# A change to a kernel

A Trainium2 kernel in Tile for eight cores. Each change is traced through the code before it is run; then its result is given, and at the end why.

## The inputs

From the reference program:

~~~python
D_MODEL = 2048
BATCH = 1
SEQ = 512
DEPTH = 1
CHUNK = 64
Q_BLOCK = 128
N_ATTN_HEADS = 8
ATTN_HEAD_DIM = 64
ATTN_V_DIM = 2 * ATTN_HEAD_DIM
ATTN_WIDTH = N_ATTN_HEADS * ATTN_V_DIM
CONV_WIDTH = D_MODEL - ATTN_WIDTH
CONV_GROUPS = 8
CONV_K = 3
D_FF = (8 * D_MODEL + 3 * 256 - 1) // (3 * 256) * 256
ROPE_THETA = 10000.0
EPS = 1e-6
SUBLN_EPS = 1e-5
QK_COLS = N_ATTN_HEADS * 2 * ATTN_HEAD_DIM
IN_COLS = 2 * QK_COLS + ATTN_WIDTH + 3 * CONV_WIDTH
kernel_name = "hybrid_diffattn_shortconv_block"
_drawn_inputs = setup_float32
def setup_float32(seed: int = 0) -> dict:
    key = jax.random.key(0)
    ks = jax.random.split(key, 16)
    f32 = jnp.float32
    nrm = lambda k, shape, s: jax.random.normal(k, shape, f32) * s
    return {
        "x": jax.random.normal(ks[0], (BATCH, SEQ, D_MODEL), f32),
        "attn_norm_w": 1.0 + nrm(ks[1], (DEPTH, D_MODEL), 0.02),
        "w_in": nrm(ks[2], (DEPTH, D_MODEL, IN_COLS), D_MODEL ** -0.5),
        "q_norm_w": 1.0 + nrm(ks[3], (DEPTH, ATTN_HEAD_DIM), 0.02),
        "k_norm_w": 1.0 + nrm(ks[4], (DEPTH, ATTN_HEAD_DIM), 0.02),
        "lambda_q1": nrm(ks[5], (DEPTH, ATTN_HEAD_DIM), 0.1),
        "lambda_k1": nrm(ks[6], (DEPTH, ATTN_HEAD_DIM), 0.1),
        "lambda_q2": nrm(ks[7], (DEPTH, ATTN_HEAD_DIM), 0.1),
        "lambda_k2": nrm(ks[8], (DEPTH, ATTN_HEAD_DIM), 0.1),
        "subln_w": 1.0 + nrm(ks[9], (DEPTH, ATTN_V_DIM), 0.02),
        "conv_w": nrm(ks[10], (DEPTH, CONV_K, CONV_WIDTH), CONV_K ** -0.5),
        "w_out": nrm(ks[11], (DEPTH, D_MODEL, D_MODEL), D_MODEL ** -0.5),
        "ffn_norm_w": 1.0 + nrm(ks[12], (DEPTH, D_MODEL), 0.02),
        "w_gate": nrm(ks[13], (DEPTH, D_MODEL, D_FF), D_MODEL ** -0.5),
        "w_up": nrm(ks[14], (DEPTH, D_MODEL, D_FF), D_MODEL ** -0.5),
        "w_down": nrm(ks[15], (DEPTH, D_FF, D_MODEL), D_FF ** -0.5),
    }
def setup_float32(seed=0):
    import zlib
    import numpy as np
    out = dict(_drawn_inputs(seed))
    spreads = {}
    factors = {'q_norm_w': 4.83,
     'k_norm_w': 6.155,
     'lambda_q1': 8.0,
     'lambda_k2': 3.214,
     'subln_w': 5.561,
     'ffn_norm_w': 4.991}
    for name, (base, spread) in spreads.items():
        noise = np.random.default_rng([zlib.crc32(name.encode()), seed]).standard_normal(out[name].shape)
        drawn = base * np.exp(spread * noise) if base else spread * noise
        out[name] = __import__('jax').numpy.asarray(drawn.astype(out[name].dtype))
    for name, factor in factors.items():
        out[name] = (out[name] * factor).astype(out[name].dtype)
    return out
def setup_inputs():
    return {k: jnp.asarray(v).astype(jnp.bfloat16) for k, v in setup_float32(0).items()}
~~~

## The kernel

This version passes the check below. Lines that stand in the diff are not repeated here, as marked.

~~~python
import numpy as np
from concourse import mybir
import concourse.bass as bass
from concourse.masks import make_identity
BF = mybir.dt.bfloat16
F16 = mybir.dt.float16
F32 = mybir.dt.float32
ALU = mybir.AluOpType
ACTF = mybir.ActivationFunctionType
AX = mybir.AxisListType
CORES = ("core_a", "core_b", "hbm")
EPS = 1e-6
SUBLN_EPS = 1e-5
LAM_INIT = 0.2
def input_shard_spec():
    return {
        "x": (None, CORES, None),
        "w_out": (None, None, CORES),
        "w_gate": (None, None, CORES),
        "w_up": (None, None, CORES),
        "w_down": (None, None, CORES),
        "ffn_norm_w": (None, CORES),
        "conv_w": (None, None, CORES),
    }
def rope_tables():
    pos = np.arange(512, dtype=np.float32)
    inv = (np.float32(10000.0) ** (-np.arange(0, 64, 2, dtype=np.float32) / np.float32(64))).astype(np.float32)
    ang = pos[:, None] * inv[None, :]
    t = np.concatenate([np.cos(ang), np.sin(ang)], axis=1).astype(np.float32)
    return np.ascontiguousarray(t.reshape(4, 128, 64).transpose(1, 0, 2).reshape(128, 256))
def kernel(tc, ins, outs):
    nc = tc.nc
    with nc.allow_non_contiguous_dma("small vectors and column blocks"), nc.allow_low_precision("half-precision intermediates"):
        build(tc, nc, ins, outs)
def build(tc, nc, ins, outs):
    sy, act, ve, po, pe = nc.sync, nc.scalar, nc.vector, nc.gpsimd, nc.tensor
    GROUPS = [list(range(8))]
    cs_dram = nc.inline_tensor(rope_tables(), name="rope_cs")
    x, w_in = ins["x"][0], ins["w_in"][0]
    def gate(d, on):
        tc.add_manual_dep(d.ins, on.ins.name, mybir.DependencyInfo(mybir.DependencyClass.Sync, mybir.DependencyReason.DATA),
                          reason="keep the DMA queue free for the exchange")
        return d
    def rsqrt(out, tmp, in_, scale, eps):
        act.activation(tmp, in_, ACTF.Ln, scale=scale, bias=eps)
        act.activation(out, tmp, ACTF.Exp, scale=-0.5)
# ... lines 47 to 53 stand in the diff
        wu = kp.tile([128, 16, 704], BF, name="wu")
        wc = kp.tile([128, 16, 128], BF, name="wc")
        ev_h = [kp.tile([128, 8, 528], BF, name=f"ev_h{i}") for i in range(2)]
        ident_b = kp.tile([128, 128], BF, name="ident_b")
        ident_h = kp.tile([128, 128], F16, name="ident_h")
        ident_f = kp.tile([128, 128], F32, name="ident_f")
        ones_f = kp.tile([128, 128], F32, name="ones_f")
        ones_b = kp.tile([128, 1], BF, name="ones_b")
        eps_t = kp.tile([128, 2], F32, name="eps_t")
        mhalf = kp.tile([128, 8], F32, name="mhalf")
        fw = kp.tile([128, 2], BF, name="fw")
        fwf = kp.tile([128, 2], F32, name="fwf")
        h_bf = kp.tile([128, 2, 512], BF, name="h_bf")
        hsend = [kp.tile([128, 528], BF, name=f"hsend{i}") for i in range(2)]
        rB = [kp.tile([128, 256], F32, name=f"rB{i}") for i in range(2)]
        early = tc.sbuf_pool(name="early", bufs=1, side="right")
        with early as ep, tc.sbuf_pool(name="tmp", bufs=2, side="right") as tp:
            ev_x = [ep.tile([128, 4, 8, 64], F16, name=f"ev_x{i}") for i in range(4)]
            ev_mc = [ep.tile([128, 8, 256], BF, name=f"ev_mc{i}") for i in range(2)]
            ev_ma = [ep.tile([128, 8, 256], BF, name=f"ev_ma{i}") for i in range(2)]
            win = ep.tile([128, 16, 6, 128], BF, name="win")
            xin = ep.tile([128, 1024], BF, name="xin")
            xin2 = ep.tile([64, 2048], BF, name="xin2")
            xcol = ep.tile([64, 8, 256], BF, name="xcol")
            cs = ep.tile([128, 4, 64], F32, name="cs")
            nwx = ep.tile([128, 16], BF, name="nwx")
            qkw = ep.tile([128, 4, 64], BF, name="qkw")
            lamin = ep.tile([128, 4, 64], BF, name="lamin")
            subw = ep.tile([128, 1], BF, name="subw")
            cwb = ep.tile([128, 3], BF, name="cwb")
            sy.dma_start(out=xin[:], in_=x.rearrange("s (h c) -> (s h) c", h=2))
            act.dma_start(out=nwx[:].rearrange("p (h j) -> p h j", h=2), in_=ins["attn_norm_w"][0].rearrange("(h p j) -> p h j", h=2, j=8))
            act.preload_act_table_set("natural_log_exp_and_others")
            pid = nc.sync.partition_id()
            wsrc = w_in.rearrange("(h p j) (b c) -> p h j b c", h=2, j=8, b=6)
            def load_win(b, k0, k1):
                h = k0 // 8
                return sy.dma_start(out=win[:, k0:k1, b, :], in_=wsrc[:, h, k0 - 8 * h:k1 - 8 * h, b, bass.ds(pid * 128, 128)])
            for b in range(3):
                load_win(b, 0, 4)
            for b in range(2):
                load_win(b, 4, 8)
            sy.dma_start(out=qkw[:, 0, :], in_=ins["q_norm_w"][0].partition_broadcast(128))
            sy.dma_start(out=qkw[:, 2, :], in_=ins["k_norm_w"][0].partition_broadcast(128))
            sy.dma_start(out=cs[:], in_=cs_dram[:, :].rearrange("p (t c) -> p t c", t=4))
            for i, n in enumerate(("lambda_q1", "lambda_k1", "lambda_q2", "lambda_k2")):
                sy.dma_start(out=lamin[:, i, :], in_=ins[n][0].partition_broadcast(128))
            gsrc = ins["w_gate"][0].rearrange("(k p) c -> p k c", p=128)
            usrc = ins["w_up"][0].rearrange("(k p) c -> p k c", p=128)
            make_identity(nc, ident_b[:])
            po.memset(mhalf[:], -0.5)
            po.memset(eps_t[:, 0:1], EPS)
            po.memset(eps_t[:, 1:2], SUBLN_EPS)
            ve.tensor_copy(ident_f[:], ident_b[:])
            ve.tensor_copy(ident_h[:], ident_b[:])
            ve.memset(ones_f[:], 1.0)
            ve.memset(ones_b[:], 1.0)
            mskA = ep.tile([128, 128], BF, name="mskA")
            mskB = ep.tile([128, 64], BF, name="mskB")
            ve.memset(mskA[:], 0.0)
            for c in range(2):
                ve.memset(mskA[64 * c:64 * c + 1, 0:64], 1.0)
            ve.memset(mskB[:], -1e30)
            pairm = ep.tile([128, 64, 2], BF, name="pairm")
            iv = ident_f[:].rearrange("p (a b) -> p a b", b=2)
            for b in range(2):
                ve.tensor_tensor(out=pairm[:, :, b], in0=iv[:, :, 0], in1=iv[:, :, 1], op=ALU.add)
            lamv = ep.tile([128, 2], F32, name="lamv")
            lprod = ep.tile([128, 2, 64], F32, name="lprod")
            ldot = ep.tile([128, 2], F32, name="ldot")
            lexp = ep.tile([128, 2], F32, name="lexp")
            lv = lamin[:].rearrange("p (a b) d -> p a b d", b=2)
            qkwf = ep.tile([128, 4, 64], F32, name="qkwf")
# ... lines 127 to 147 stand in the diff
                    cc.remote_dma_broadcast_einops(dst[:], src, remote_sem=cc.sems[sem], repeat="R p f -> S p R f")
                    cc.wait_inc(cc.sems[sem], 16, acquire=[dst[:]])
                sqd = ep.tile([128, 1024], BF, name="sqd")
                ssx = ep.tile([128, 2], F32, name="ssx")
                r1 = ep.tile([128, 2], F32, name="r1")
                act.activation(sqd[:, 0:512], xin[:, 0:512], ACTF.Square, accum_out=ssx[:, 0:1])
                ve.tensor_tensor_reduce(out=sqd[:, 512:1024], in0=xin[:, 512:1024], in1=xin[:, 512:1024], scale=1.0, scalar=0.0,
                                        op0=ALU.mult, op1=ALU.add, accum_out=ssx[:, 1:2])
                sps = trp.tile([128, 1], F32, name="tr")
                ssh = ep.tile([128, 4], BF, name="ssh")
                ve.tensor_copy(ssh[:, 0:2], ssx[:])
                ve.tensor_tensor(out=ssh[:, 2:4], in0=ssx[:], in1=ssh[:, 0:2], op=ALU.subtract)
                for i in range(4):
                    pe.matmul(sps[:], lhsT=pairm[:].rearrange("p a b -> p (a b)"), rhs=ssh[:, i:i + 1], start=i == 0, stop=i == 3)
                rsqrt(r1[:, 1:2], r1[:, 0:1], sps[:], 1.0 / 2048, eps_t[:, 0:1])
                xsc = ep.tile([128, 1024], F16, name="xsc")
                ve.tensor_scalar(xsc[:], xin[:], r1[:, 1:2], None, op0=ALU.mult)
                xv = xsc[:].rearrange("s (d k) -> s k d", k=8)
                pst = [trp.tile([128, 4, 64, 2], F16, name="tr") for _ in range(2)]
                for j in range(8):
                    pe.transpose(pst[j // 4][:, j % 4].rearrange("p s h -> p (s h)"), xv[:, j, :], ident_h[:])
                pend = None
# ... lines 170 to 175 stand in the diff
                        gate(w, pend)
                        pend = None
                    if i == 1:
                        pend = gate(load_win(2, 4, 8), w)
                        for b in range(3):
                            load_win(b, 8, 12)
                        sy.dma_start(out=xin2[:], in_=x)
                    elif i == 2:
                        pend = gate(load_win(0, 12, 16), w)
                        for b in range(1, 3):
                            load_win(b, 12, 16)
                        sy.dma_start(out=subw[:], in_=ins["subln_w"][0].rearrange("(p o) -> p o", o=1))
                        sy.dma_start(out=cwb[:], in_=ins["conv_w"][0].rearrange("k c -> c k"))
                        sy.dma_start(out=fw[:], in_=ins["ffn_norm_w"][0].rearrange("(t p) -> p t", t=2))
                    elif i == 3:
                        gate(load_win(4, 0, 8), w)
                        load_win(4, 8, 16)
                        for b in (5, 3):
                            for k0 in (0, 8):
                                load_win(b, k0, k0 + 8)
                        sy.dma_start(out=wout[:], in_=ins["w_out"][0].rearrange("(e p) c -> p e c", p=128))
                    e = ev_x[i]
                    sem = cc.sems[i]
                    cc.remote_dma_broadcast_einops(e[:], xs[:], remote_sem=sem, repeat="R p k s -> S p k R s")
                    cc.wait_inc(sem, 16, acquire=[e[:]])
# ... lines 201 to 213 stand in the diff
                ve.tensor_copy(cw[:], cwb[:])
                ve.tensor_copy(fwf[:], fw[:])
                qkT = ep.tile([128, 2, 512], F16, name="qkT")
                v_sb = ep.tile([128, 4, 128], BF, name="v_sb")
                u_sb = ep.tile([128, 514], F32, name="u_sb")
# ... lines 219 to 355 stand in the diff
                        for k in range(0, 16, 4):
                            for w, src in ((wg, gsrc), (wu, usrc)):
                                d = sy.dma_start(out=w[:, k:k + 4, c0:c1], in_=src[:, k:k + 4, c0:c1])
# ... lines 359 to 391 stand in the diff
            wd = lp.tile([128, 5, 8, 256], BF, name="wd")
            wd5 = lp.tile([128, 4, 256], BF, name="wd5")
            act_sb = [lp.tile([128, 6, 256], BF, name=f"act_sb{h}") for h in range(2)]
            dsrc = ins["w_down"][0].rearrange("(r f) c -> f r c", r=8)
            for j in range(5):
                sy.dma_start(out=wd[:, j], in_=dsrc[j * 128:j * 128 + 128])
            for e in range(2):
                sy.dma_start(out=wd5[e * 64:e * 64 + 64], in_=dsrc[640:704, e::2, :])
            with tc.collective(replica_groups=GROUPS, shared_outs=[t[:] for t in (*ev_a[0], *ev_a[1], *ev_o)], sems=11) as cc:
                def bcast2(dst, src, sem):
                    cc.remote_dma_broadcast_einops(dst[:], src, remote_sem=cc.sems[sem], repeat="R p f -> S p R f")
                    cc.wait_inc(cc.sems[sem], 16, acquire=[dst[:]])
                def gateup(hf):
                    st = tp.tile([128, 4], F32, name="r2")
                    ve.tensor_reduce(out=st[:, 0:2], in_=ev_h[hf][:, :, 512:516].rearrange("p r (a j) -> p j r a", j=2), axis=AX.XY, op=ALU.add)
                    po.tensor_scalar(st[:, 2:4], st[:, 0:2], 1.0 / 2048, EPS, op0=ALU.mult, op1=ALU.add)
                    rr = tp.tile([128, 2], F32, name="rr")
                    po.tensor_tensor(out=rr[:], in0=st[:, 2:4], in1=mhalf[:, 0:2], op=ALU.pow)
                    dg = tp.tile([128, 256], F32, name="dg")
                    for j in range(2):
                        ve.tensor_scalar(dg[:, j * 128:j * 128 + 128], ident_f[:], rr[:, j:j + 1], None, op0=ALU.mult)
                    def mm(w, c0):
                        ps = accp.tile([128, 256], F32, name="acc")
                        for k in range(16):
                            pe.matmul(ps[:], lhsT=w[:, k, c0:c0 + 128], rhs=ev_h[hf][:, k // 2, (k % 2) * 256:(k % 2) * 256 + 256], start=k == 0, stop=k == 15)
                        return ps
                    for j in range(6):
                        n = 128 if j < 5 else 64
                        if j < 5:
                            g = mm(wg, j * 128)
                            u = mm(wu, j * 128)
                            up, ur = u[:], rB[hf][:]
                        else:
                            if hf == 0:
                                po.tensor_copy(wc[:, :, 0:64], wg[:, :, 640:704])
                                po.tensor_copy(wc[:, :, 64:128], wu[:, :, 640:704])
                            g = mm(wc, 0)
                            up, ur = g[64:128, :], rB[hf][64:128, :]
                        if j == 0:
                            pr = trp.tile([128, 256], F32, name="tr")
                            pe.matmul(pr[:], lhsT=ones_f[:], rhs=dg[:], start=True, stop=True)
                            act.copy(rB[hf][:], pr[:])
                        g1 = tp.tile([128, 256], F32, name="g1")
                        ve.tensor_tensor(out=g1[:n], in0=g[:n], in1=rB[hf][:n], op=ALU.mult)
                        sg = tp.tile([128, 256], BF, name="sg")
                        act.activation(sg[:n], g1[:n], ACTF.Silu)
                        u1 = tp.tile([128, 256], BF, name="u1")
                        ve.tensor_tensor(out=u1[:n], in0=up, in1=ur, op=ALU.mult)
                        ve.tensor_tensor(out=act_sb[hf][:n, j, :], in0=sg[:n], in1=u1[:n], op=ALU.mult)
                        if j == 5:
                            ve.tensor_copy(act_sb[hf][64:128, 5, :], act_sb[hf][0:64, 5, :])
                        if j % 2 == 1:
                            gi = j // 2
                            bcast2(ev_a[hf][gi], act_sb[hf][:, j - 1:j + 1, :].rearrange("p a s -> p (a s)"), hf * 3 + gi)
                def down(st):
                    hf, so = st // 2, (st % 2) * 128
                    if st % 2 == 0:
                        last = ev_a[hf][2][:].rearrange("p (e o) f -> p e o f", o=2)
                        po.tensor_copy(last[64:128, :, 0, 256:512], last[64:128, :, 1, 256:512])
                    nh = 2 if st == 3 else 1
                    n = 256 // nh
                    for h in range(nh):
                        cs_ = slice(h * n, h * n + n)
                        ps = accp.tile([128, n], F32, name="acc")
                        first = True
                        for j in range(5):
                            for r in range(8):
                                pe.matmul(ps[:], lhsT=ev_a[hf][j // 2][:, r, (j % 2) * 256 + so:(j % 2) * 256 + so + 128], rhs=wd[:, j, r, cs_], start=first, stop=False)
                                first = False
                        for t in range(2):
                            if h == 0 or t == 1:
                                if nh == 1:
                                    pe.matmul(ps[:, t * 128:t * 128 + 128], lhsT=h_bf[:, t, st * 128:st * 128 + 128], rhs=ident_b[:], start=False, stop=False)
                                elif t == h:
                                    pe.matmul(ps[:], lhsT=h_bf[:, t, st * 128:st * 128 + 128], rhs=ident_b[:], start=False, stop=False)
                        for e in range(4):
                            pe.matmul(ps[:], lhsT=ev_a[hf][2][:, 2 * e, 256 + so:256 + so + 128], rhs=wd5[:, e, cs_], start=False, stop=e == 3)
                        osb = tp.tile([128, n], BF, name=f"osb{nh}")
                        ve.tensor_copy(osb[:], ps[:])
                        dst = ev_o[st + h]
                        bcast2(dst, osb[:], 6 + st + h)
                        sy.dma_start(out=outs[0][0, st * 128:st * 128 + 128, :].rearrange("s (r c) -> s r c", r=8)[:, :, cs_], in_=dst[:])
                gateup(0)
                gateup(1)
                for st in range(4):
                    down(st)
~~~

## The check

Each version is built for the chip and then run in the instruction-level simulator with its race detector on. The run must end, and the outputs must be finite and agree with the reference within bounds. A version can fail by a data race, a semaphore race, a deadlock, NaN or inf, wrong values, a read of memory that it has not written, or a refusal by the build. The simulator fills memory that was never written with NaN and refuses most reads of bytes that still belong to an earlier tile. Tile gives a tile its slot at its first write; tiles of one tag take their slots in the order in which the code first writes them, while other ready work may be reordered; a deadlock over slots is found when the kernel is built.

## Change 1, to the kernel above

~~~diff
--- before.py
+++ after.py
@@ -47,7 +47,7 @@
     keep = tc.sbuf_pool(name="keep", bufs=1)
     with tc.manual_schedule(engines={mybir.EngineType.PE, mybir.EngineType.SP, mybir.EngineType.Pool, mybir.EngineType.DVE, mybir.EngineType.Activation}), keep as kp, \
             tc.psum_pool(name="acc", bufs=4) as accp, \
-            tc.psum_pool(name="scp", bufs=1) as scp, \
+            tc.psum_pool(name="scp", bufs=2) as scp, \
             tc.psum_pool(name="trp", bufs=2) as trp:
         wout = kp.tile([128, 16, 256], BF, name="wout")
         wg = kp.tile([128, 16, 704], BF, name="wg")
@@ -127,21 +127,27 @@
             qksw = ep.tile([128, 4, 2, 32], F32, name="qksw")
             TC = ep.tile([128, 4, 4, 64], F16, name="TC")
             TS = ep.tile([128, 4, 4, 64], F16, name="TS")
-            def rope_consts():
+            def rope_weights():
                 for g in (0, 2):
                     sc = 0.125 if g == 0 else 1.0
                     wsl = qkw[:, g, :].unsqueeze(1).to_broadcast([128, 2, 64])
                     ve.tensor_scalar(qkwf[:, g:g + 2, :], wsl, sc, None, op0=ALU.mult)
                     ve.tensor_scalar(qksw[:, g:g + 2, 0, :], wsl[:, :, 32:64], -sc, None, op0=ALU.mult)
                     ve.tensor_scalar(qksw[:, g:g + 2, 1, :], wsl[:, :, 0:32], sc, None, op0=ALU.mult)
-                for st in range(4):
-                    eng = ve
-                    eng.tensor_tensor(out=TC[:, st].rearrange("p g (h d) -> p (g h) d", h=2),
-                                      in0=cs[:, st, 0:32].unsqueeze(1).to_broadcast([128, 8, 32]),
-                                      in1=qkwf[:].rearrange("p g (h d) -> p (g h) d", h=2), op=ALU.mult)
-                    eng.tensor_tensor(out=TS[:, st].rearrange("p g (h d) -> p (g h) d", h=2),
-                                      in0=cs[:, st, 32:64].unsqueeze(1).to_broadcast([128, 8, 32]),
-                                      in1=qksw[:].rearrange("p g h d -> p (g h) d"), op=ALU.mult)
+            def rope_table(st):
+                ve.tensor_tensor(out=TC[:, st].rearrange("p g (h d) -> p (g h) d", h=2),
+                                 in0=cs[:, st, 0:32].unsqueeze(1).to_broadcast([128, 8, 32]),
+                                 in1=qkwf[:].rearrange("p g (h d) -> p (g h) d", h=2), op=ALU.mult)
+                ve.tensor_tensor(out=TS[:, st].rearrange("p g (h d) -> p (g h) d", h=2),
+                                 in0=cs[:, st, 32:64].unsqueeze(1).to_broadcast([128, 8, 32]),
+                                 in1=qksw[:].rearrange("p g h d -> p (g h) d"), op=ALU.mult)
+            def lam():
+                ve.tensor_tensor(out=lprod[:], in0=lv[:, :, 0, :], in1=lv[:, :, 1, :], op=ALU.mult)
+                ve.tensor_reduce(out=ldot[:], in_=lprod[:], axis=AX.X, op=ALU.add)
+                act.activation(lexp[:], ldot[:], ACTF.Exp)
+                ve.memset(lamv[:, 0:1], 1.0)
+                ve.tensor_tensor(out=lamv[:, 1:2], in0=lexp[:, 1:2], in1=lexp[:, 0:1], op=ALU.subtract)
+                ve.tensor_scalar(lamv[:, 1:2], lamv[:, 1:2], -LAM_INIT, None, op0=ALU.add)
             cc_cm = tc.collective(replica_groups=GROUPS, shared_outs=[t[:] for t in (*ev_x, *ev_mc, *ev_ma, *ev_h, xcol)], sems=11)
             with cc_cm as cc:
                 def bcast(dst, src, sem):
@@ -170,6 +176,12 @@
                 for i in range(4):
                     h, jh = i // 2, i % 2
                     xs = ep.tile([128, 4, 64], F16, name=f"xs{i}")
+                    if i == 2:
+                        rope_weights()
+                        for st in range(4):
+                            rope_table(st)
+                    elif i == 3:
+                        lam()
                     w = ve.tensor_tensor(out=xs[:], in0=pst[jh][:, :, :, h],
                                          in1=nwx[:, 4 * i:4 * i + 4].unsqueeze(2).to_broadcast([128, 4, 64]), op=ALU.mult)
                     if pend is not None:
@@ -201,13 +213,6 @@
                 cc.remote_dma_broadcast_einops(xcol[:], xin2[:], remote_sem=cc.sems[10], rearrange="R s (S c) -> S s R c")
                 cc.wait_inc(cc.sems[10], 16, acquire=[xcol[:]])
                 xT = [ev_x[k // 4][:, k % 4].rearrange("p r s -> p (r s)") for k in range(16)]
-                rope_consts()
-                ve.tensor_tensor(out=lprod[:], in0=lv[:, :, 0, :], in1=lv[:, :, 1, :], op=ALU.mult)
-                ve.tensor_reduce(out=ldot[:], in_=lprod[:], axis=AX.X, op=ALU.add)
-                act.activation(lexp[:], ldot[:], ACTF.Exp)
-                ve.memset(lamv[:, 0:1], 1.0)
-                ve.tensor_tensor(out=lamv[:, 1:2], in0=lexp[:, 1:2], in1=lexp[:, 0:1], op=ALU.subtract)
-                ve.tensor_scalar(lamv[:, 1:2], lamv[:, 1:2], -LAM_INIT, None, op0=ALU.add)
                 subf = ep.tile([128, 1], F32, name="subf")
                 ve.tensor_scalar(subf[:], subw[:], 1.0 - LAM_INIT, None, op0=ALU.mult)
                 cw = ep.tile([128, 3], F32, name="cw")
@@ -219,137 +224,278 @@
                 ve.memset(u_sb[:, 0:2], 0.0)
                 mixc = [ep.tile([128, 256], BF, name=f"mixc{i}") for i in range(2)]
                 mixa = [ep.tile([128, 256], BF, name=f"mixa{i}") for i in range(2)]
+                LAT = {"PE": 0.15, "ACT": 0.15, "DVE": 0.14}
+                free = {"PE": 8.8, "ACT": 8.0, "DVE": 17.5}
                 chains = []
-                clock = [0.0]
+                class Ring:
+                    def __init__(self, n):
+                        self.n, self.rel = n, []
+                    def avail(self):
+                        return 0.0 if len(self.rel) < self.n else self.rel[-self.n]
+                    def take(self):
+                        self.rel.append(None)
+                        return len(self.rel) - 1
+                racc, rsc, rtr = Ring(4), Ring(2), Ring(2)
+                ev = {}
+                def at(*names):
+                    def f():
+                        ts = [ev.get(n) for n in names]
+                        return None if None in ts else max(ts)
+                    return f
+                def spawn(prio, gen):
+                    chains.append([prio, gen, next(gen)])
+                def run():
+                    while chains:
+                        best = None
+                        for c in chains:
+                            eng, dur, ready = c[2][:3]
+                            t = ready() if callable(ready) else ready
+                            if t is None:
+                                continue
+                            for ring in c[2][3:]:
+                                a = ring.avail()
+                                t = None if a is None or t is None else max(t, a)
+                            if t is None:
+                                continue
+                            t = max(t, free[eng])
+                            if best is None or (t, c[0]) < best[0]:
+                                best = ((t, c[0]), c)
+                        (t, _), c = best
+                        eng, dur = c[2][:2]
+                        free[eng] = t + dur
+                        try:
+                            c[2] = c[1].send(t + dur + LAT[eng])
+                        except StopIteration:
+                            chains.remove(c)
+                XRDY = [8.8, 10.8, 15.2, 19.3]
                 def qkv():
-                    A = [accp.tile([128, 384], F32, name="acc") for _ in range(4)]
+                    A = [None] * 4
                     order = [(k, j) for k in range(12) for j in range(4)] + [(k, j) for hf in range(2) for k in range(12, 16) for j in (2 * hf, 2 * hf + 1)]
+                    idx = [0] * 4
                     for k, j in order:
+                        t = yield ("PE", 0.197, XRDY[k // 4], *((racc,) if k == 0 else ()))
+                        if k == 0:
+                            A[j] = accp.tile([128, 384], F32, name="acc")
+                            idx[j] = racc.take()
                         pe.matmul(A[j][:], lhsT=xT[k][:, j * 128:j * 128 + 128], rhs=win[:, k, 0:3, :].rearrange("p b c -> p (b c)"),
                                   start=k == 0, stop=k == 15)
-                        yield 0.2
                         if k == 15:
-                            chains.append([clock[0] + 0.3, attn(j, A[j])])
-                def attn(st, A):
-                    sq = tp.tile([128, 4, 64], F32, name="sq")
+                            spawn(j, attn(j, A[j], idx[j], t))
+                def attn(st, A, ia, tA):
+                    t = yield ("ACT", 0.26, tA)
+                    sq = tp.tile([128, 4, 64], F32, name="sq", bufs=3)
                     act.activation(sq[:].rearrange("p g d -> p (g d)"), A[:, 0:256], ACTF.Square)
-                    ss = tp.tile([128, 4], F32, name="ss")
+                    t = yield ("DVE", 0.34, t)
+                    ss = tp.tile([128, 4], F32, name="ss", bufs=4)
                     ve.tensor_reduce(out=ss[:], in_=sq[:], axis=AX.X, op=ALU.add)
-                    rs = tp.tile([128, 2, 4], F32, name="rs")
-                    rsqrt(rs[:, 1], rs[:, 0], ss[:], 1.0 / 64, eps_t[:, 0:1])
-                    qn = tp.tile([128, 4, 2, 32], F16, name="qn")
+                    rs = tp.tile([128, 2, 4], F32, name="rs", bufs=4)
+                    t = yield ("ACT", 0.19, t)
+                    act.activation(rs[:, 0], ss[:], ACTF.Ln, scale=1.0 / 64, bias=eps_t[:, 0:1])
+                    t = yield ("ACT", 0.1, t)
+                    act.activation(rs[:, 1], rs[:, 0], ACTF.Exp, scale=-0.5)
+                    tq = yield ("DVE", 0.34, t)
+                    qn = tp.tile([128, 4, 2, 32], F16, name="qn", bufs=3)
                     ve.tensor_tensor(out=qn[:].rearrange("p g h d -> p g (h d)"), in0=A[:, 0:256].rearrange("p (g d) -> p g d", g=4),
                                      in1=rs[:, 1].unsqueeze(2).to_broadcast([128, 4, 64]), op=ALU.mult)
-                    act.copy(v_sb[:, st, :], A[:, 256:384])
-                    t1 = tp.tile([128, 256], F16, name="t1")
-                    t2 = tp.tile([128, 4, 2, 32], F16, name="t2")
+                    t1 = tp.tile([128, 256], F16, name="t1", bufs=3)
+                    t2 = tp.tile([128, 4, 2, 32], F16, name="t2", bufs=3)
                     TSv = TS[:, st].rearrange("p g (h d) -> p g h d", h=2)
                     for h in range(2):
+                        t = yield ("DVE", 0.14, tq)
                         ve.tensor_tensor(out=t2[:, :, h, :], in0=qn[:, :, 1 - h, :], in1=TSv[:, :, h, :], op=ALU.mult)
+                    t = yield ("DVE", 0.2, tq)
                     ve.tensor_tensor(out=t1[:], in0=qn[:].rearrange("p g h d -> p (g h d)"), in1=TC[:, st].rearrange("p g d -> p (g d)"), op=ALU.mult)
-                    qk = tp.tile([128, 4, 64], F16, name="qk")
+                    t = yield ("DVE", 0.2, t)
+                    qk = tp.tile([128, 4, 64], F16, name="qk", bufs=3)
                     ve.tensor_tensor(out=qk[:].rearrange("p g d -> p (g d)"), in0=t1[:], in1=t2[:].rearrange("p g h d -> p (g h d)"), op=ALU.add)
-                    yield 2.6 + 1.7 * (st % 2)
+                    tv = yield ("ACT", 0.16, tA)
+                    act.copy(v_sb[:, st, :], A[:, 256:384])
+                    racc.rel[ia] = max(tv, tq)
+                    t = yield ("PE", 0.2, t, rtr)
                     pt = trp.tile([128, 2, 128], F16, name="tr")
+                    ir = rtr.take()
                     for i in range(2):
                         pe.transpose(pt[:, i, :], qk[:, 2 * i:2 * i + 2, :].rearrange("p g d -> p (g d)"), ident_h[:])
+                    t = yield ("ACT", 0.26, t)
                     act.copy(qkT[:, :, st * 128:st * 128 + 128], pt[:])
-                    yield 0.7
+                    rtr.rel[ir] = t
+                    ev["kT", st] = t
                     nk = (st + 1) * 128
-                    S = scp.tile([128, 2, 512], F32, name="S")
+                    kr = at(*[("kT", i) for i in range(st + 1)])
+                    p = tp.tile([128, 2, 512], F16, name="p", bufs=3)
+                    l = tp.tile([128, 2], F32, name="l", bufs=4)
+                    nm = tp.tile([128, 2], F32, name="nm", bufs=4)
+                    def scores(out, c):
+                        pe.matmul(out[:, :nk], lhsT=qkT[c * 64:c * 64 + 64, 0, st * 128:st * 128 + 128], rhs=qkT[c * 64:c * 64 + 64, 1, 0:nk],
+                                  start=True, stop=False)
+                        pe.matmul(out[:, nk - 64:nk], lhsT=mskA[c * 64:c * 64 + 64, :], rhs=mskB[c * 64:c * 64 + 64, :], start=False, stop=True)
+                    if st < 2:
+                        t = yield ("PE", 0.3 + 0.05 * st, kr, rsc)
+                        S = scp.tile([128, 2, 256], F32, name="S")
+                        isc = [rsc.take()]
+                        for c in range(2):
+                            scores(S[:, c], c)
+                        t = yield ("DVE", 0.33 + 0.27 * st, t)
+                        ve.tensor_reduce(out=nm[:], in_=S[:, :, :nk], axis=AX.X, op=ALU.max, negate=True)
+                        Sc, tc_ = [S[:, 0], S[:, 1]], [t, t]
+                    else:
+                        Sc, tc_, isc = [], [], []
+                        for c in range(2):
+                            t = yield ("PE", 0.07 + 0.07 * (st + 1), kr, rsc)
+                            S = scp.tile([128, 512], F32, name="S")
+                            isc.append(rsc.take())
+                            scores(S, c)
+                            Sc.append(S)
+                            tc_.append(t)
+                        for c in range(2):
+                            t = yield ("DVE", 0.1 + 0.13 * (st + 1), tc_[c])
+                            ve.tensor_reduce(out=nm[:, c:c + 1], in_=Sc[c][:, :nk], axis=AX.X, op=ALU.max, negate=True)
+                            tc_[c] = t
                     for c in range(2):
-                        pe.matmul(S[:, c, :nk], lhsT=qkT[c * 64:c * 64 + 64, 0, st * 128:st * 128 + 128], rhs=qkT[c * 64:c * 64 + 64, 1, 0:nk],
-                                  start=True, stop=False)
-                        pe.matmul(S[:, c, nk - 64:nk], lhsT=mskA[c * 64:c * 64 + 64, :], rhs=mskB[c * 64:c * 64 + 64, :], start=False, stop=True)
-                    nm = tp.tile([128, 2], F32, name="nm")
-                    ve.tensor_reduce(out=nm[:], in_=S[:, :, :nk], axis=AX.X, op=ALU.max, negate=True)
-                    p = tp.tile([128, 2, 512], F16, name="p")
-                    l = tp.tile([128, 2], F32, name="l")
-                    for c in range(2):
-                        act.activation(p[:, c, :nk], S[:, c, :nk], ACTF.Exp, bias=nm[:, c:c + 1], accum_out=l[:, c:c + 1])
-                    rl = tp.tile([128, 2], F32, name="rl")
+                        t = yield ("ACT", 0.24 + 0.105 * (st + 1), tc_[c])
+                        act.activation(p[:, c, :nk], Sc[c][:, :nk], ACTF.Exp, bias=nm[:, c:c + 1], accum_out=l[:, c:c + 1])
+                        if st >= 2 or c == 1:
+                            rsc.rel[isc[c if st >= 2 else 0]] = t
+                    rl = tp.tile([128, 2], F32, name="rl", bufs=4)
+                    t = yield ("DVE", 0.08, t)
                     ve.reciprocal(rl[:], l[:])
+                    t = yield ("DVE", 0.07, t)
                     ve.tensor_tensor(out=rl[:], in0=rl[:], in1=lamv[:], op=ALU.mult)
                     dg = [tp.tile([128, 128], F16 if c == 0 else BF, name=f"dg{c}") for c in range(2)]
+                    tr = t
                     for c in range(2):
+                        t = yield ("DVE", 0.16, tr)
                         ve.tensor_scalar(dg[c][:], (ident_h, ident_b)[c][:], rl[:, c:c + 1], None, op0=ALU.mult)
-                    yield 1.6 + 0.6 * (st + 1)
+                    t = yield ("PE", 0.14 * (st + 1), t, rtr)
                     pt = trp.tile([128, 4, 128], F32, name="tr")
+                    ir = rtr.take()
                     for j in range(st + 1):
                         for c in range(2):
                             pe.matmul(pt[:, j, :], lhsT=p[:, c, j * 128:j * 128 + 128], rhs=dg[c][:], start=c == 0, stop=c == 1)
+                    t = yield ("ACT", 0.06 + 0.105 * (st + 1), t)
                     aT = tp.tile([128, 4, 128], BF, name="aT")
                     act.copy(aT[:, :st + 1, :], pt[:, :st + 1, :])
-                    yield 0.6 + 0.1 * st
+                    rtr.rel[ir] = t
+                    t = yield ("PE", 0.07 * (st + 1), t, rtr)
                     o = trp.tile([128, 128], F32, name="tr")
+                    ir = rtr.take()
                     for j in range(st + 1):
                         pe.matmul(o[:], lhsT=aT[:, j, :], rhs=v_sb[:, j, :], start=j == 0, stop=j == st)
+                    t = yield ("ACT", 0.25, t)
                     osq = tp.tile([128, 128], F32, name="osq")
-                    so = tp.tile([128, 4], F32, name="so")
+                    so = tp.tile([128, 4], F32, name="so", bufs=4)
                     act.activation(osq[:], o[:], ACTF.Square, accum_out=so[:, 0:1])
-                    rsqrt(so[:, 2:3], so[:, 1:2], so[:, 0:1], 1.0 / 128, eps_t[:, 1:2])
+                    t = yield ("ACT", 0.19, t)
+                    act.activation(so[:, 1:2], so[:, 0:1], ACTF.Ln, scale=1.0 / 128, bias=eps_t[:, 1:2])
+                    t = yield ("ACT", 0.1, t)
+                    act.activation(so[:, 2:3], so[:, 1:2], ACTF.Exp, scale=-0.5)
+                    t = yield ("DVE", 0.2, t)
                     on = tp.tile([128, 128], BF, name="on")
-                    act.activation(on[:], o[:], ACTF.Copy, scale=so[:, 2:3])
-                    yield 1.3
+                    ve.tensor_scalar(on[:], o[:], so[:, 2:3], None, op0=ALU.mult)
+                    rtr.rel[ir] = t
+                    t = yield ("PE", 0.07, t, rtr)
                     po_ = trp.tile([128, 128], BF, name="tr")
+                    ir = rtr.take()
                     pe.transpose(po_[:], on[:], ident_b[:])
+                    t = yield ("DVE", 0.2, t)
                     ve.tensor_scalar(mixa[st // 2][:, (st % 2) * 128:(st % 2) * 128 + 128], po_[:], subf[:, 0:1], None, op0=ALU.mult)
+                    rtr.rel[ir] = t
+                    ev["a", st] = t
                     if st % 2 == 1:
                         bcast(ev_ma[st // 2], mixa[st // 2][:], 4 + st // 2)
-                def conv():
-                    c_sb = ep.tile([128, 512], F32, name="c_sb")
-                    for b in (4, 5):
-                        ps = accp.tile([128, 512], F32, name="acc")
-                        for k in range(16):
-                            pe.matmul(ps[:], lhsT=win[:, k, b, :], rhs=xT[k], start=k == 0, stop=k == 15)
-                            yield 0.265
-                        if b == 4:
-                            act.copy(c_sb[:], ps[:])
-                    t0 = ep.tile([128, 512], F32, name="t0")
+                        ev["ma", st // 2] = max(t, ev["a", st - 1]) + 2.6
+                c_sb = ep.tile([128, 512], F32, name="c_sb")
+                t0 = ep.tile([128, 512], F32, name="t0")
+                def conv_c(ps, ia, t):
+                    t = yield ("ACT", 0.5, t)
+                    act.copy(c_sb[:], ps[:])
+                    racc.rel[ia] = t
+                    ev["c"] = t
+                def conv_taps(ps, ia, t):
+                    tu = 0.0
                     for hf in range(2):
                         c0 = hf * 256
+                        tt = t0[:, c0:c0 + 256]
+                        tu = yield ("DVE", 0.34, max(t, ev["c"]))
                         ve.tensor_tensor(out=u_sb[:, 2 + c0:258 + c0], in0=ps[:, c0:c0 + 256], in1=c_sb[:, c0:c0 + 256], op=ALU.mult)
-                        tt = t0[:, c0:c0 + 256]
+                        if hf == 1:
+                            racc.rel[ia] = tu
+                        tu = yield ("ACT", 0.4, tu)
                         act.activation(tt, u_sb[:, 2 + c0:258 + c0], ACTF.Copy, scale=cw[:, 2:3])
+                        tu = yield ("DVE", 0.4, tu)
                         ve.scalar_tensor_tensor(out=tt, in0=u_sb[:, 1 + c0:257 + c0], scalar=cw[:, 1:2], in1=tt, op0=ALU.mult, op1=ALU.add)
+                        tu = yield ("DVE", 0.4, tu)
                         ve.scalar_tensor_tensor(out=tt, in0=u_sb[:, c0:256 + c0], scalar=cw[:, 0:1], in1=tt, op0=ALU.mult, op1=ALU.add)
+                        ev["t0", hf] = tu
+                def conv_b(hf, ps, ia, t):
+                    t = yield ("DVE", 0.34, lambda: None if ev.get(("t0", hf)) is None else max(t, ev["t0", hf]))
+                    ve.tensor_tensor(out=mixc[hf][:], in0=ps[:], in1=t0[:, hf * 256:hf * 256 + 256], op=ALU.mult)
+                    racc.rel[ia] = t
+                    bcast(ev_mc[hf], mixc[hf][:], 8 + hf)
+                    ev["mc", hf] = t + 2.6
+                def conv():
+                    for b in (4, 5):
+                        for k in range(16):
+                            t = yield ("PE", 0.265, 22.0, *((racc,) if k == 0 else ()))
+                            if k == 0:
+                                ps = accp.tile([128, 512], F32, name="acc")
+                                ia = racc.take()
+                            pe.matmul(ps[:], lhsT=win[:, k, b, :], rhs=xT[k], start=k == 0, stop=k == 15)
+                        spawn(5, (conv_c if b == 4 else conv_taps)(ps, ia, t))
                     for hf in range(2):
-                        ps = accp.tile([128, 256], F32, name="acc")
                         for k in range(16):
+                            t = yield ("PE", 0.133, 0.0, *((racc,) if k == 0 else ()))
+                            if k == 0:
+                                ps = accp.tile([128, 256], F32, name="acc")
+                                ia = racc.take()
                             pe.matmul(ps[:], lhsT=win[:, k, 3, :], rhs=xT[k][:, hf * 256:hf * 256 + 256], start=k == 0, stop=k == 15)
-                            yield 0.133
-                        ve.tensor_tensor(out=mixc[hf][:], in0=ps[:], in1=t0[:, hf * 256:hf * 256 + 256], op=ALU.mult)
-                        bcast(ev_mc[hf], mixc[hf][:], 8 + hf)
+                        spawn(4, conv_b(hf, ps, ia, t))
                 def outproj(hf):
-                    pss = [accp.tile([128, 256], F32, name="acc") for _ in range(2)]
+                    pss, ia = [None, None], [0, 0]
                     for half in range(2):
                         for t in range(2):
-                            ps = pss[t]
                             for i in range(8):
                                 e = i + 8 if half == 0 else i
                                 rhs = ev_mc[hf][:, i, :] if half == 0 else ev_ma[hf][:, i, :]
-                                pe.matmul(ps[:], lhsT=wout[:, e, t * 128:t * 128 + 128], rhs=rhs, start=half == 0 and i == 0, stop=half == 1 and i == 7)
-                                yield 0.133
+                                first = half == 0 and i == 0
+                                tt = yield ("PE", 0.133, at(("mc", hf)) if half == 0 else at(("ma", hf)), *((racc,) if first else ()))
+                                if first:
+                                    pss[t] = accp.tile([128, 256], F32, name="acc")
+                                    ia[t] = racc.take()
+                                ps = pss[t]
+                                pe.matmul(ps[:], lhsT=wout[:, e, t * 128:t * 128 + 128], rhs=rhs, start=first, stop=half == 1 and i == 7)
                             if half == 0:
+                                yield ("PE", 0.14, 0.0)
                                 for j in range(4):
                                     pe.matmul(ps[:, j * 64:j * 64 + 64], lhsT=xcol[:, 4 * hf + j, t * 128:t * 128 + 128],
                                               rhs=ident_b[0:64, 0:64], start=False, stop=False)
-                    sqs = []
-                    for t in range(2):
-                        ps = pss[t]
-                        sq = tp.tile([128, 256], BF, name="hsq", bufs=4)
-                        act.activation(sq[:], ps[:], ACTF.Square)
-                        sqs.append(sq)
-                        ve.tensor_scalar(hsend[hf][:, t * 256:t * 256 + 256], ps[:], fwf[:, t:t + 1], None, op0=ALU.mult)
-                        act.copy(h_bf[:, t, hf * 256:hf * 256 + 256], ps[:])
-                    sp = trp.tile([128, 2], F32, name="tr")
-                    for j in range(2):
-                        for t in range(2):
-                            pe.matmul(sp[:, j:j + 1], lhsT=sqs[t][:, j * 128:j * 128 + 128], rhs=ones_b[:], start=t == 0, stop=t == 1)
+                            else:
+                                spawn(4, hpost(hf, t, ps, ia[t], tt))
+                hsq = [[None, None], [None, None]]
+                def hpost(hf, t, ps, ia, tt):
+                    ta = yield ("ACT", 0.26, tt)
+                    hsq[hf][t] = tp.tile([128, 256], BF, name="hsq", bufs=4)
+                    act.activation(hsq[hf][t][:], ps[:], ACTF.Square)
+                    tb = yield ("DVE", 0.34, tt)
+                    ve.tensor_scalar(hsend[hf][:, t * 256:t * 256 + 256], ps[:], fwf[:, t:t + 1], None, op0=ALU.mult)
+                    if t == 1:
+                        t2 = yield ("PE", 0.2, ta, rtr)
+                        sp = trp.tile([128, 2], F32, name="tr")
+                        ir = rtr.take()
+                        for j in range(2):
+                            for q in range(2):
+                                pe.matmul(sp[:, j:j + 1], lhsT=hsq[hf][q][:, j * 128:j * 128 + 128], rhs=ones_b[:], start=q == 0, stop=q == 1)
+                        t2 = yield ("DVE", 0.1, t2)
+                        ve.tensor_copy(hsend[hf][:, 512:514], sp[:])
+                        t2 = yield ("DVE", 0.1, t2)
+                        ve.tensor_tensor(out=hsend[hf][:, 514:516], in0=sp[:], in1=hsend[hf][:, 512:514], op=ALU.subtract)
+                        rtr.rel[ir] = t2
+                        bcast(ev_h[hf], hsend[hf][:], 6 + hf)
+                    tc_ = yield ("ACT", 0.26, tt)
+                    act.copy(h_bf[:, t, hf * 256:hf * 256 + 256], ps[:])
+                    racc.rel[ia] = max(tb, tc_)
+                for hf in range(2):
                     ve.memset(hsend[hf][:, 512:528], 0.0)
-                    ve.tensor_copy(hsend[hf][:, 512:514], sp[:])
-                    ve.tensor_tensor(out=hsend[hf][:, 514:516], in0=sp[:], in1=hsend[hf][:, 512:514], op=ALU.subtract)
-                    bcast(ev_h[hf], hsend[hf][:], 6 + hf)
                 def gu_loads():
                     prev = []
                     for c0, c1 in ((0, 256), (256, 704)):
@@ -359,33 +505,12 @@
                                 if len(prev) >= 3:
                                     gate(d, prev[-3])
                                 prev.append(d)
-                def dense():
-                    yield from qkv()
-                    gu_loads()
-                    yield from conv()
-                    yield from outproj(0)
-                    yield from outproj(1)
-                dn = dense()
-                live = True
-                while live or chains:
-                    ready = [c for c in chains if c[0] <= clock[0]]
-                    if ready:
-                        c = min(ready, key=lambda q: q[0])
-                        d = next(c[1], None)
-                        if d is None:
-                            chains.remove(c)
-                        else:
-                            clock[0] += 0.2
-                            c[0] = clock[0] + d
-                        continue
-                    if live:
-                        d = next(dn, None)
-                        if d is None:
-                            live = False
-                        else:
-                            clock[0] += d
-                    else:
-                        clock[0] = min(c[0] for c in chains)
+                gu_loads()
+                spawn(9, qkv())
+                spawn(10, conv())
+                spawn(11, outproj(0))
+                spawn(12, outproj(1))
+                run()
         with tc.sbuf_pool(name="late", bufs=1, side="right") as lp, tc.sbuf_pool(name="tmp2", bufs=3, side="right") as tp:
             ev_a = [[lp.tile([128, 8, 512], BF, name=f"ev_a{h}{g}") for g in range(3)] for h in range(2)]
             ev_o = [lp.tile([128, 8, 256 if s < 3 else 128], BF, name=f"ev_o{s}") for s in range(5)]
~~~

### Trace

1. The diff in order.
- `scp` goes from `bufs=1` to `bufs=2`.
- `rope_consts` splits into `rope_weights` and `rope_table`, and the lambda block becomes `lam()`.
- Both are now called inside the xs loop, at `i == 2` and `i == 3`. The old calls after the `xcol` exchange are removed.
- The dense and attention generators are replaced by `Ring`, `spawn`, `run` and per-instruction yields. Tags touched: acc, S, tr, sq, ss, rs, qn, t1, t2, qk, p, l, nm, rl, dg, aT, osq, so, on, hsq.
- S changes shape. `on` moves from ACT to DVE.
- The `hsend` memsets and `gu_loads()` run before the scheduler.

2. PSUM banks. The old S, `[128, 2, 512]` F32, is 4096 bytes, two banks, one buffer. The new S is `[128, 2, 256]` or `[128, 512]` F32, 2048 bytes each, two buffers. Total 4 + 2 + 2 = 8 banks, as before. For st=1, nk=256, which just fits the 256-column half.

3. SBUF growth: one extra sq (1024), qn, t1, t2, qk (512 each), p (2048) and small tiles, about 5.5 KB. The nameable tiles give keep about 82,000 bytes, early about 94,400 and tmp about 22,600, near 199,000 with small padding on top. The Trainium skill's SBUF page gives about 208 KiB usable, 212,992 bytes. The margin is over 10 KB.

4. Moved rope code. `rope_weights` reads `qkw` and `rope_table` reads `cs`. Both loads stand on `sy` before the xs loop, ungated. `lam()` reads `lamin`, loaded in the same group, and `lexp` comes from ACT behind the earlier `rsqrt`. Could xs2 or xs3 wait on something that waits on them? The gates only hold later `load_win` DMAs on `w`; none of these loads is gated, so no cycle. TC, TS and `lamv` are written well before attn reads them.

5. Scheduler and slots. The five engines keep written order, so a slot deadlock needs a tile first written before its predecessor's last reader is written. `avail()` returns `self.rel[-self.n]`, None until that tile is marked released, and the code after each ring yield takes at once. Are the marks late enough?
- A: `racc.rel[ia] = max(tv, tq)` follows the Square, qn and v_sb copy.
- conv c: after its copy. Taps: at `hf == 1`, after the second u multiply. conv_b: after mixc.
- hpost: after Square, scale and h_bf copy.
- tr: each mark follows its last reader; `o` is marked after the new DVE `on`.
- S: for st<2 after c=1, otherwise per c.

All marks follow the last read.

6. Hold-and-wait on S: chains 2 and 3 each take two of two slots. Could chain 3 take one between chain 2's pair? Chain 3's `kr` is a maximum over kT 0..3, a superset of chain 2's, so its time is never earlier. The ring and PE times are shared, and a tie goes to prio 2. Chain 2 always gets its second slot first. Takes run S0, S1, S2a, S2b, S3a, S3b, and each finds its second predecessor released by an exp that needs no further S.

7. Hold-and-wait on acc. qkv takes 0..3; conv takes 4 when A0 is marked. outproj(0) takes two and waits for `ma`, which needs attn, which uses only S and tr at that stage. outproj(1) waits for mc1, after conv's last take. If its second take needs outproj(0)'s first tile, outproj(0) does not wait on outproj(1). tr users hold no second tr: pt is marked before o, and o before po_. No cycle.

8. SBUF rings that `Ring` does not guard. p has 3 buffers for four chains: is chain 0's pt matmul written before chain 3's exp? S3a needs chain 2's exp, and S2a needs chain 0's exp. Between these lie two score rounds, reductions and exps, over 2 us of modelled time, while chain 0 needs about 0.5 us of DVE work at top priority plus a tr slot. dg has 2: chain 2's dg comes after its exp, so chain 0's pt is ahead. qn, t1, t2, qk have 3: chains 0 and 1 start near 20.8, chains 2 and 3 near 22.5, and chain 0 is through its DVE steps near 23.3, before chain 3's qn. aT, osq and on follow the same stagger. hsq has 4 tiles in all.

9. Python-order hazards. `conv_taps` evaluates `ev["c"]` as soon as it is spawned. Its spawn comes 16 matmuls of 0.265, 4.2 us, after conv_c is spawned. The run picks the smallest time, so conv_c is missed only if ACT is filled for all 4.2 us by attention; those chains alternate with DVE and PE and leave ACT gaps. `ev["a", st - 1]` at odd st: the even chain starts earlier with lower prio and is no longer per step. hpost with t=1 reads `hsq[hf][0]` and broadcasts `hsend`: the t=0 chain is ready about 1 us earlier and, on a tie, is first in the list because the comparison is strict. Its Square and hsend write come first.

10. Accumulation bits. In S, c=0's two matmuls finish before c=1's `start=True`. The Trainium skill's PSUM page says that flag clears bits in the bank, not data, so c=0's finished sums stand. The mask matmul adds to columns just set. Concurrent acc groups sit in separate banks; outproj's xcol pieces add to columns already set.

11. Engine legality: `ve.tensor_scalar(on[:], o[:], so[:, 2:3], ...)` has one PSUM input, an SBUF scalar and SBUF output, legal on VectorE. The hsend memset at 512:528 precedes the 512:516 writes on the same tile and engine, and columns 516:528 stay zero for the broadcast.

12. `gu_loads()` only moves earlier on SP. wg and wu are keep tiles with no former owner, and the gates chain backward three loads. The sends use distinct sems: ma 4–5, h 6–7, mc 8–9, xcol 10. One program gives the same order on every core.

13. Weighing: the riskiest new access is the shared two-slot S ring across chains 2 and 3. It is closed by `kr` covering a superset and by the `(t, c[0])` tie-break. The unguarded p and dg rings come next, closed by the stagger. No fault stands, so the forecast is a pass.

Verdict before the run: it passes the check (chance of passing: 84 in 100).

### Result

The version failed with a data race.

~~~text
concourse.bass_interp.WorkerRaceCondition: Worker process crashed during simulation: 1 (exit code 1), 2 (exit code 1), 3 (exit code 1), 4 (exit code 1), 5 (exit code 1), 6 (exit code 1), 7 (exit code 1), 8 (exit code 1)
Worker 1 raised bass_rust.PsumBankConflict: PSUM bank conflict (core 0): PE WRITE(S_443) and the earlier PE WRITE(S_443) both use PSUM bank 4, partitions 0-31, and nothing orders them: the earlier instruction is PE instruction #172 and engine PE is only synchronized with PE instructions through #162. PSUM collision: two Tensor Engine matmuls from different row tiles (stationary operands at SBUF partitions 0 and 64, tiling mode 64x128) write the same PSUM bank quadrant (partitions 0-127 and 0-127) without ordering. The PE array runs different row tiles of one tiling mode concurrently; on trn2 t [cut]
Prior Instruction I-445 :  PE Matmult out=[dt.float32@S_443_set+64:[[512, 128], [1, 64]]] in=[dt.bfloat16@mskB_181_set:[[64, 64], [1, 64]], dt.bfloat16@mskA_180_set:[[128, 64], [1, 128]]] start_tensor_calc=False stop_tensor_calc=True tile_size=(64, 128) tile_position=(0, 0) ldweights=False  layer=timed_kernel
Current Instruction I-446 :  PE Matmult out=[dt.float32@S_443_set+256:[[512, 128], [1, 128]]] in=[dt.float16@qkT_288_set+66048:[[1024, 64], [1, 128]], dt.float16@qkT_288_set+65536:[[1024, 64], [1, 128]]] start_tensor_calc=True stop_tensor_calc=False tile_size=(64, 128) tile_position=(64, 0) ldweights=False  layer=timed_kernel
Prior Instruction Traceback:
File "kernel.py", line 34, in kernel
build(tc, nc, ins, outs)
File "kernel.py", line 513, in build
run()
File "kernel.py", line 267, in run
c[2] = c[1].send(t + dur + LAT[eng])
File "kernel.py", line 337, in attn
scores(S[:, c], c)
~~~

## Trying a fix

PE writes S_443 twice in PSUM bank 4 unordered: prior I-445, PE instruction #172, is c=0's mask matmul at +64, tile_position (0, 0); current I-446 is c=1's first score matmul at +256, tile_position (64, 0). PE is synchronized only through #162; the message is cut. For st=0, `nk - 64` is 64 and `S[:, 1]` begins at column 256 of one 512-column bank. The change's `[128, 2, 256]` tile set this off; the old `[128, 2, 512]` gave each c a bank. Step 10 checked only accumulation bits. Chain 1 repeats the slip. A repair can separate the row tiles by bank. The printed st>=2 branch already does so with one `[128, 512]` tile per c; using it for every st keeps two ring slots and eight banks.

~~~diff
--- before.py
+++ after.py
@@ -330,31 +330,20 @@
                                   start=True, stop=False)
                         pe.matmul(out[:, nk - 64:nk], lhsT=mskA[c * 64:c * 64 + 64, :], rhs=mskB[c * 64:c * 64 + 64, :], start=False, stop=True)
-                    if st < 2:
-                        t = yield ("PE", 0.3 + 0.05 * st, kr, rsc)
-                        S = scp.tile([128, 2, 256], F32, name="S")
-                        isc = [rsc.take()]
-                        for c in range(2):
-                            scores(S[:, c], c)
-                        t = yield ("DVE", 0.33 + 0.27 * st, t)
-                        ve.tensor_reduce(out=nm[:], in_=S[:, :, :nk], axis=AX.X, op=ALU.max, negate=True)
-                        Sc, tc_ = [S[:, 0], S[:, 1]], [t, t]
-                    else:
-                        Sc, tc_, isc = [], [], []
-                        for c in range(2):
-                            t = yield ("PE", 0.07 + 0.07 * (st + 1), kr, rsc)
-                            S = scp.tile([128, 512], F32, name="S")
-                            isc.append(rsc.take())
-                            scores(S, c)
-                            Sc.append(S)
-                            tc_.append(t)
-                        for c in range(2):
-                            t = yield ("DVE", 0.1 + 0.13 * (st + 1), tc_[c])
-                            ve.tensor_reduce(out=nm[:, c:c + 1], in_=Sc[c][:, :nk], axis=AX.X, op=ALU.max, negate=True)
-                            tc_[c] = t
+                    Sc, tc_, isc = [], [], []
+                    for c in range(2):
+                        t = yield ("PE", 0.07 + 0.07 * (st + 1), kr, rsc)
+                        S = scp.tile([128, 512], F32, name="S")
+                        isc.append(rsc.take())
+                        scores(S, c)
+                        Sc.append(S)
+                        tc_.append(t)
+                    for c in range(2):
+                        t = yield ("DVE", 0.1 + 0.13 * (st + 1), tc_[c])
+                        ve.tensor_reduce(out=nm[:, c:c + 1], in_=Sc[c][:, :nk], axis=AX.X, op=ALU.max, negate=True)
+                        tc_[c] = t
                     for c in range(2):
                         t = yield ("ACT", 0.24 + 0.105 * (st + 1), tc_[c])
                         act.activation(p[:, c, :nk], Sc[c][:, :nk], ACTF.Exp, bias=nm[:, c:c + 1], accum_out=l[:, c:c + 1])
-                        if st >= 2 or c == 1:
-                            rsc.rel[isc[c if st >= 2 else 0]] = t
+                        rsc.rel[isc[c]] = t
                     rl = tp.tile([128, 2], F32, name="rl", bufs=4)
                     t = yield ("DVE", 0.08, t)
~~~

Every S tile now holds one c, so no bank sees both row tiles without a wait for the exp that reads it. The ring's eight takes run in chain order, because each `kr` covers the earlier chains and a tie goes to the lower prio; each c keeps its slot. PSUM stays at eight banks. The new risk is a changed engine order over the unguarded `dg` and `p` buffers, but chain 2 now waits for chain 1's exps, which widens those gaps. A hidden second fault remains possible. Chance of passing: 87 in 100.

The patched version passed the check.

The pass confirms that giving each `c` its own S tile removes the collision; the patched version was not run on a chip. This is a cure, with no added wait between the two row tiles. It gives up the joint S tile and single reduction for `st < 2`, and chain 1's first scores now wait for chain 0's exp. One `[128, 2, 512]` tile with `bufs=1` would also separate the banks, but would undo the two-slot ring.

## Why change 1 failed

The deciding rule is in the PSUM page that step 10 names: different row tiles may not access one bank at the same time, and software must order them. Before the change the second dimension's step, 512 × 4 = 2048 bytes, put each `c` in its own bank. The hazard is a real one on trn2: that page measures error 1004 for such pairs at four or more fp32 columns per matmul. This kernel on a chip: not run.

The trace in hindsight. Step 10 is where the forecast failed: "In S, c=0's two matmuls finish before c=1's `start=True`." It took queue order as enough to keep the two apart, and tested the pair only for accumulation bits. The Trainium skill's TensorE page says matmuls start and end in program order but, on different row groups, overlap, with starts about 4 ns apart. The slices `c * 64:c * 64 + 64` of `qkT` and `mskA` in `lhsT` show two row tiles.

Step 2 had the other half: it found S to be 2048 bytes and that nk=256 "just fits", yet counted only total banks. It never asked which bank each `c` had before and after. Together those lines give the collision without a run.

Step 4 is wrong that "The gates only hold later `load_win` DMAs on `w`": `gate(w, pend)` also makes the xs2 and xs3 writes wait for a `load_win`. That load is gated only on the previous `w`, so its "no cycle" still stands.

Step 13's "No fault stands" falls with step 10.

To carry over. When a change shrinks or merges a PSUM tile, recompute the bank of each slice, and check whether matmuls whose stationary operands start at different partitions (0 and 64 here) now write one bank with nothing but PE queue order between them.
